# A change to a kernel

A Trainium2 kernel in raw Bass. Each change is traced through the code before it is run; then its result is given, and at the end why.

## The inputs

From the reference program:

~~~python
D_MODEL = 1024
BATCH = 1
SEQ = 256
DEPTH = 2
HEAD_DIM = 64
MIX_WIDTH = D_MODEL
N_HEADS_A = (MIX_WIDTH // 2) // (2 * HEAD_DIM)
DV_A = 2 * HEAD_DIM
N_HEADS_B = (MIX_WIDTH // 2) // HEAD_DIM
DILATED_PATTERNS = ((128, 1), (512, 4), (2048, 16))
N_HEADS_C = (MIX_WIDTH // 2) // HEAD_DIM
MOBA_BLOCK = 256
MOBA_TOPK = 3
MOBA_Q_CHUNK = 16
N_HEADS_D = (MIX_WIDTH // 2) // HEAD_DIM
FORGET_BIAS_INIT = 4.0
Q_BLOCK = 128
NUM_BUCKETS = 32
MAX_DISTANCE = 128
N_BIAS_HEADS = max(N_HEADS_A + N_HEADS_B, N_HEADS_C)
D_FF = -(-8 * D_MODEL // (3 * 256)) * 256
LN_EPS = 1e-5
DEEPNORM_ALPHA = (2 * DEPTH) ** 0.25
DEEPNORM_BETA = (8 * DEPTH) ** -0.25
ATTN_SCALE = HEAD_DIM ** -0.5
AB_SIZES = [N_HEADS_A * 2 * HEAD_DIM, N_HEADS_A * 2 * HEAD_DIM, N_HEADS_A * DV_A,
            N_HEADS_B * HEAD_DIM, N_HEADS_B * HEAD_DIM, N_HEADS_B * HEAD_DIM]
CD_SIZES = [N_HEADS_C * HEAD_DIM] * 3 + [N_HEADS_D * HEAD_DIM] * 3 + [N_HEADS_D]
IN_AB = sum(AB_SIZES)
def setup_inputs(seed=0):
    out = dict(first_inputs(seed))
    for name, value in second_inputs(seed + 1).items():
        if name != "x":
            out[name + "_2"] = value
    return out
def setup_inputs(seed=0):
    import zlib
    import numpy as np
    out = dict(_drawn_inputs(seed))
    spreads = {}
    factors = {'b_ada': 2.987,
     'diff_subln_g': 8.0,
     'forget_b': 24.696,
     'ssd_conv_b_2': 3.359,
     's5_a_re_2': 64.0,
     's5_b_re_2': 2.892,
     's5_b_im_2': 2.887,
     's5_c_re_2': 2.883,
     's5_c_im_2': 2.886,
     's5_b_glu_2': 8.0,
     'attn_q_norm_2': 8.0,
     'attn_k_norm_2': 8.0,
     'attn_rel_bias_2': 8.0,
     'pool_scale_2': 3.12}
    for name, (base, spread) in spreads.items():
        noise = np.random.default_rng([zlib.crc32(name.encode()), seed]).standard_normal(out[name].shape)
        drawn = base * np.exp(spread * noise) if base else spread * noise
        out[name] = jnp.asarray(drawn.astype(out[name].dtype))
    for name, factor in factors.items():
        out[name] = (out[name] * factor).astype(out[name].dtype)
    return out
~~~

## The kernel

This version passes the check below. Parts that the changes do not touch are left out, as marked.

~~~python
from contextlib import ExitStack
import numpy as np
import concourse.bass as bass
from concourse import mybir
F32 = mybir.dt.float32
F32R = mybir.dt.float32r
BF16 = mybir.dt.bfloat16
ACT = mybir.ActivationFunctionType
ALU = mybir.AluOpType
AX = mybir.AxisListType
P = 128
T = 256
TT = T // P
D = 1024
KC = D // P
# ... lines 16 to 38 left out
TR = {n: i for i, n in enumerate(["ab", "o_ab", "ff0", "cd", "o_cd", "ff1", "f1a", "even", "o_even", "f2a", "f1b",
# ... lines 40 to 42 left out
LO0 = USED0 = EVAC0 = 3
C_FF1, C_MIX, C_FF2, C_CONVB, C_CONVW, C_SSDN, C_GLUB, C_PSCALE, C_S5D, C_SUBLN, C_QN, C_KN = (
    0, 16, 32, 48, 56, 88, 92, 96, 100, 104, 105, 106)
NCOL = 107
# ... lines 47 to 61 left out
    add = np.stack([causal] * 4 + [dilated] * 8 + [causal] * 8).astype(np.float32)
# ... lines 63 to 68 left out
def build_program(nc, a, out):
    ctx = ExitStack()
    with ctx:
# ... lines 72 to 75 left out
        bank = [ctx.enter_context(nc.psum_tensor(f"bank{i}", [P, 512], F32)) for i in range(8)]
# ... lines 77 to 80 left out
        t32 = sb("t32", [P, KC, T])
        hH = sb("hH", [P, KC, T], F32R)
        hL = sb("hL", [P, KC, T], F32R)
        mix = sb("mix", [P, 10368])
# ... lines 85 to 87 left out
        ident = sb("ident", [P, P])
        ones = sb("ones", [P, P])
        zeros = sb("zeros", [P, 640], BF16)
        cols = sb("cols", [P, NCOL])
        colC = sb("colC", [P, 48])
        adaC = sb("adaC", [P, 2, 32])
        lower = sb("lower", [P, P])
        upper = sb("upper", [P, P])
        silc = sb("silc", [P, KC])
# ... lines 97 to 103 left out
        rowR = sb("rowR", [P, T])
# ... lines 105 to 113 left out
        qT = carve(mix, 0, KC, T)
        kT = carve(mix, 2048, KC, T)
        v = carve(mix, 4096, TT, D)
        bias = carve(mix, 6144, 12, T)
        sW = carve(mix, 9216, 2, 384)
        sil = carve(mix, 0, TT, UC)
        act = carve(mix, 512, TT, UC)
        tF = carve(mix, 1024, KC, T)
        ada_raw = carve(late, 0, 2, KC * 512)
# ... lines 123 to 129 stand in the diff
              "odd": (carve(late, 4096, 512), carve(late, 4608, 256))}
        late_acc = [carve(mix, at, 512) for at in (3072, 3584, 8192, 8704)]
        ada_b = carve(late, 9216, 2, 512)
        first_b = gate1[:].rearrange("p a (b c) -> p (a b) c", c=512)
        raw_full = [sem(f"raw_full{i}") for i in range(RING)]
        ada_full = [sem(f"ada_full{i}") for i in range(2)]
        hi_ready, lo_ready, unit_used = sem("hi_ready"), sem("lo_ready"), sem("unit_used")
        proj_evac = sem("proj_evac")
        ada_step = [sem(f"ada_step{i}") for i in range(2)]
        ada_mm = [sem(f"ada_mm{i}") for i in range(2)]
        ada_out = [sem(f"ada_out{i}") for i in range(2)]
        nat_ready, tr_done, t32_ready, t32_odd, th_ready, tl_ready = (
            sem(s) for s in ("nat_ready", "tr_done", "t32_ready", "t32_odd", "th_ready", "tl_ready"))
# ... lines 143 to 151 left out
        setup_in, toep_out, toep_in, out_done = (sem(s) for s in ("setup_in", "toep_out", "toep_in", "out_done"))
        events = {}
        def ev(name):
            if name not in events:
                events[name] = sem("e_" + name)
            return events[name]
# ... lines 158 to 183 left out
        def toep_tile(row, heads):
            return bass.AP(toep, row * TOEP, [[1, P], [TOEP, heads], [1, T]])
# ... lines 186 to 192 left out
        PAIR0 = {"ab": 0, "cd": 8, "odd": 16}
        def copies(name, p):
            return {"ab": p if p <= 4 else 2 * p - 4, "cd": 12 + 2 * p, "odd": 28 + 2 * p}[name]
        def shared_values(name, p):
            return name == "ab" and p < 4
# ... lines 198 to 204 stand in the diff
        SUM_BANK = {n: (4, 5, 6, 7) if n in ("o_ab", "o_cd") else (0, 1, 4, 5) if n == "o_even" else (0, 1, 2, 3) for n in SUMS}
        O_BANK = (4, 5, 0, 1)
        BUSY = {"ff0": (5, 9), "cd": (2, 5), "ff1": (5, 9), "f1a": (2, 9), "even": (0, 6)}
        BUSY_BANK = {n: 4 if n in ("ff0", "ff1") else 0 for n in TR}
# ... lines 209 to 218 left out
        ones_col = ones[:, 0:1]
# ... lines 220 to 226 left out
        lam = carve(small, 64, 8)
# ... lines 228 to 231 left out
        neg_lam = small[:, 138:139]
# ... lines 233 to 240 left out
        SET = 6144
        rows = mix[0:NCOL, SET:SET + P]
# ... lines 243 to 486 left out
        def even_act(act_e, A, step, split_py, row_copy, upper_part):
# ... lines 488 to 490 left out
            def first_tap(k):
                act_e.wait_ge(proj_evac, u0 + k + 1 + EVAC0)
                for c in (2 * k, 2 * k + 1):
                    last = A(xbcT[:, c, :], xpad[:, c, 0:T], ACT.Identity, scale=cols[:, C_CONVW + c:C_CONVW + c + 1],
                             bias=cols[:, C_CONVB + c:C_CONVB + c + 1])
# ... lines 496 to 592 left out
        def even_dve(dve, step, split_py, lower_part):
            TTn, TS, STT = dve.tensor_tensor, dve.tensor_scalar, dve.scalar_tensor_tensor
# ... lines 595 to 843 left out
        def odd_act(act_e, A, step, split_py, row_copy, pair_probs, pair_copy, pair_out, pair_direct):
# ... lines 845 to 878 left out
            for g, c in enumerate((2, 3, 6, 7)):
                last = A(t32[:, c, :], bank[6 + g // 2][:, (g % 2) * T:(g % 2) * T + T], ACT.Copy,
                         scale=cols[:, C_PSCALE + g:C_PSCALE + g + 1])
# ... lines 882 to 905 left out
        def odd_dve(dve, step, split_py, pair_maxima, pair_normalise, lower_parked, lower_direct):
            TTn, TS = dve.tensor_tensor, dve.tensor_scalar
# ... lines 908 to 992 left out
        def _(sp):
            def unit(slot, n, src):
                sp.wait_ge(lo_ready, n + (LO0 - RING + 1))
                dst, half = raw[:, slot, :].rearrange("p (k c) -> p k c", k=src.shape[1]), src.shape[1] // 2
                for k in (0, half):
                    sp.dma_start(dst[:, k:k + half, :], src[:, k:k + half, :]).then_inc(raw_full[slot], 16)
# ... lines 999 to 1006 left out
            def straight(name, units, first=0):
                for u, src in enumerate(units[first:], first):
                    n = START[name] + u
                    unit(n % RING, n, src)
            def ffn(name):
                wg, g0, wu, u0, wd = ffn_w[name]
                n0 = START[name]
                def gate_up(slot, n, half, c0):
                    sp.wait_ge(lo_ready, n + (LO0 - RING + 1))
                    dst = raw[:, slot, :].rearrange("p (k c) -> p k c", c=2 * UC)
                    for at, w, first in ((0, wg, g0), (UC, wu, u0)):
                        src = w[D // 2 * half:D // 2 * half + D // 2, bass.ds(c0 + first, UC)].rearrange("(k p) c -> p k c", p=P)
                        sp.dma_start(dst[:, :, at:at + UC], src).then_inc(raw_full[slot], 16)
                gate_up(n0 % RING, n0, 0, 0)
                gate_up((n0 + 1) % RING, n0 + 1, 1, 0)
                with sp.Fori(1, FC - 1) as i:
                    n = i * 3 + (n0 - 1)
                    gate_up((n0 + 2) % RING, n, 0, i * UC)
                    gate_up((n0 + 3) % RING, n + 1, 1, i * UC)
                    unit((n0 + 4) % RING, n + 2, row_unit(wd, i * UC - UC))
                gate_up((n0 + 29) % RING, n0 + 29, 0, FF - UC)
# ... lines 1028 to 1053 stand in the diff
            straight("o_cd", [row_unit(o_w["o_cd"], UC * u) for u in range(4)])
            ffn("ff1")
            ffn("f1a")
            straight("even", [col_unit(a["even_w_in_2"][0], c) for c in EVEN_COLS])
            straight("o_even", [row_unit(o_w["o_even"], UC * u) for u in range(4)])
            ffn("f2a")
            ffn("f1b")
            straight("odd", [col_unit(a["odd_w_in_2"][0], c) for c in ODD_COLS])
            straight("o_odd", [row_unit(o_w["o_odd"], UC * u) for u in (2, 3, 0, 1)])
            ffn("f2b")
            for n, (tt, h) in enumerate(((0, 0), (0, 1), (1, 0), (1, 1))):
                c = slice(512 * h, 512 * h + 512)
                sp.wait_ge(ev("x_final"), n + 1)
                sp.dma_start(out[0][P * tt:P * tt + P, c], x[:, tt, c]).then_inc(out_done, 16)
            sp.wait_ge(out_done, 64)
        @block.gpsimd
        def _(pool):
# ... lines 1071 to 1073 left out
            def ada(l, slot, c0, used):
                pool.wait_ge(ada_step[slot], used)
                pool.dma_start(ada_b[0:1, slot, :], a["b_ada"][l:l + 1, bass.ds(c0, 512)]).then_inc(ada_full[slot], 16)
                pool.dma_start(ada_raw[:, slot, :].rearrange("p (k c) -> p k c", k=KC),
                               a["w_ada"][l][:, bass.ds(c0, 512)].rearrange("(k p) c -> p k c", p=P))\
                    .then_inc(ada_full[slot], 16)
            def late_halves(l, c0, used):
                rows = ada_raw[:, 1, :].rearrange("p (k c) -> p k c", k=KC)
                src = a["w_ada"][l][:, bass.ds(c0, 512)].rearrange("(k p) c -> p k c", p=P)
                pool.wait_ge(ada_step[1], used + 44)
                pool.dma_start(ada_b[0:1, 1, :], a["b_ada"][l:l + 1, bass.ds(c0, 512)]).then_inc(ada_full[1], 16)
                pool.dma_start(rows[:, 0:KC // 2, :], src[:, 0:KC // 2, :]).then_inc(ada_full[1], 16)
                pool.wait_ge(ada_step[1], used + 48)
                pool.dma_start(rows[:, KC // 2:KC, :], src[:, KC // 2:KC, :]).then_inc(ev("late_half"), 16)
# ... lines 1088 to 1098 left out
            pool.wait_ge(ev("toep_rows"), 2)
            pool.dma_start(toep.ap()[0:20, :], toepA).then_inc(toep_out, 16)
# ... lines 1101 to 1110 stand in the diff
            ada(0, 1, 3584, 24)
            ada(0, 0, 2560, 24)
            ada(0, 1, 4096, 32)
# ... lines 1114 to 1118 left out
            def load_ln(l, n):
                pool.dma_start(lnv[:, 0, :], a["ln_g"][l, n:n + 1, :].to_broadcast([P, D])).then_inc(ln_loaded, 16)
                pool.dma_start(lnv[:, 1, :], a["ln_b"][l, n:n + 1, :].to_broadcast([P, D])).then_inc(ln_loaded, 16)
            for l in range(2):
                pool.wait_ge(nat_ready, 2 * TR[("o_ab", "o_cd")[l]] + 2)
# ... lines 1124 to 1126 left out
                if l == 0:
                    pool.dma_start(bias[:, 0:8, :], toep_tile(12, 8)).then_inc(toep_in, 16)
# ... lines 1129 to 1238 left out
        def _(act_e):
# ... lines 1240 to 1247 left out
            def split_py(n):
                split(n % RING, n, n // RING + 1)
            def ada_evac(slot, cnt, gdst=None, cdst=None, b=None):
                act_e.wait_ge(ada_mm[slot], cnt + 2)
                if gdst is not None:
                    A(gdst, bank[b or 7][:], ACT.Copy, bias=1.0).then_inc(ada_out[slot], 1)
                else:
                    A(cdst, bank[b or (0, 3)[slot]][:, 0:4], ACT.Copy).then_inc(ada_out[slot], 1)
            def upper_part(name, g):
                if name in T32_ODD and g % 2:
                    act_e.wait_ge(t32_odd, T32_ODD[name] + g // 2 + 1)
                else:
                    act_e.wait_ge(t32_ready, T32[name] + (g // 2 if name in T32_ODD else g) + 1)
                A(hH[:, 2 * g:2 * g + 2, :], t32[:, 2 * g:2 * g + 2, :], ACT.Copy).then_inc(th_ready, 1)
# ... lines 1262 to 1290 left out
            def transposed(name, scale=None, offset=0.0, groups=4, direct=False):
                for g in range(groups):
                    if not direct:
                        if g % 2 == 0:
                            act_e.wait_ge(tr_done, TRD[name] + g + 2)
                            for c in (2 * g + 2, 2 * g + 3):
                                last = A(t32[:, c, :], bank[TURN_BANK[name][1 + g]][:, (c % 2) * T:(c % 2) * T + T], ACT.Identity,
                                         scale=scale(c), bias=offset(c) if offset else 0.0)
                            last.then_inc(t32_odd, 1)
                        upper_part(name, g)
                        continue
                    act_e.wait_ge(tr_done, TRD[name] + g + 1)
                    order = backwards if name == "o_odd" else blocks
                    for c in (2 * g, 2 * g + 1):
                        last = A(blocks(hH[:, c, :]), order(bank[TURN_BANK[name][g]][:, (c % 2) * T:(c % 2) * T + T]), ACT.Copy,
                                 scale=scale(c) if scale else 1.0)
                    last.then_inc(th_ready, 1)
            def mixer(name, o, l):
# ... lines 1309 to 1319 left out
                def upper_turned(g):
                    act_e.wait_ge(tr_done, TRD[o] + g + 1)
                    for c in (2 * g, 2 * g + 1):
                        last = A(blocks(hH[:, c, :] if g else aH[:, c, :]), backwards(bank[O_BANK[g]][:, (c % 2) * T:(c % 2) * T + T]), ACT.Copy,
                                 scale=cols[:, C_SUBLN:C_SUBLN + 1])
# ... lines 1325 to 1501 left out
            def normed_piece(name, e, tt, half):
                g = 2 * tt + half
                act_e.wait_ge(tr_done, TRD[name] + g + 1)
                for k in range(4):
                    c = 4 * half + k
                    last = A(tF[:, c, tt * P:tt * P + P], bank[TURN_BANK[name][g]][:, k * P:k * P + P], ACT.Identity,
                             scale=lnS[:, e, c:c + 1], bias=lnS[:, e, 8 + c:9 + c])
# ... lines 1509 to 1529 left out
            def rms_pieces(name, early):
                for tt in range(TT):
                    square(name, tt)
                    for half in range(2):
                        act_e.wait_ge(t32_ready, T32[name] + 2 * tt + half + 1)
                        upper_piece(tt, half)
                    split_py(early if tt == 0 else START[name] + 2)
            def square(name, tt):
                if name == "f1a":
                    act_e.wait_ge(ev("x_done"), 7 + tt)
                else:
                    act_e.wait_ge(nat_ready, 2 * TR[name] + tt + 1)
                step(A(junk, x[:, tt, :], ACT.Square, scale=1.0 / 32.0, accum_out=xss[:, tt:tt + 1]))
                A(std[:, tt:tt + 1], xss[:, tt:tt + 1], ACT.Sqrt, bias=eps_rms).then_inc(ssq_ready, 1)
            def rms_turned(name, scale, direct):
                square(name, 0)
                split_py(START[name] + 1)
                transposed(name, scale, direct=direct)
                square(name, 1)
                split_py(START[name] + 2)
            def row_copy(name):
                act_e.wait_ge(row_mm, ROW[name] + 1)
                A(rowR[:], bank[7][:, T:2 * T], ACT.Copy).then_inc(row_ready, 1)
# ... lines 1553 to 1563 stand in the diff
                            (C_GLUB, a["s5_b_glu_2"]), (C_PSCALE, a["pool_scale_2"]), (C_SUBLN, a["diff_subln_g"])):
                n = int(np.prod(src.shape)) // P
                load(rows[at:at + n, :], src.rearrange("a (k p) -> (a k) p", p=P))
            load(rows[C_S5D:C_S5D + 4, :], a["s5_d_2"][0].rearrange("(m g) i -> m (g i)", m=4))
            for at, src in ((C_QN, a["attn_q_norm_2"]), (C_KN, a["attn_k_norm_2"])):
                load(rows[at:at + 1, 0:HD], src)
                load(rows[at:at + 1, HD:P], src)
            load(rowC[0:16, :], a["s5_a_re_2"][0].rearrange("(n g) p -> n (g p)", g=2))
            load(rowC[16:32, :], a["s5_a_im_2"][0].rearrange("(n g) p -> n (g p)", g=2))
# ... lines 1573 to 1590 stand in the diff
            for l, (p, o, f) in enumerate((("ab", "o_ab", "ff0"), ("cd", "o_cd", "ff1"))):
                joined = lambda at, e: (lambda c: lnS[:, e, at + c:at + c + 1])
# ... lines 1593 to 1598 left out
                if l == 0:
                    root(1, 0)
                    root(1, 1)
                    act_e.wait_ge(ada_mm[1], 15)
                    A(adaC[:, 1, 16:32], bank[1][:, 0:16], ACT.Copy).then_inc(ada_out[1], 1)
# ... lines 1604 to 1625 left out
        def _(dve):
            step = Chain(dve, v_step)
            TTn, TS, STT = dve.tensor_tensor, dve.tensor_scalar, dve.scalar_tensor_tensor
            def split(slot, n):
# ... lines 1630 to 1632 left out
                TTn(wL[:, slot, :], raw[:, slot, :], wH[:, slot, :].bitcast(F32), ALU.subtract).then_inc(lo_ready, 1)
            def split_py(n):
                split(n % RING, n)
            def split_quarters(n):
                dve.wait_ge(hi_ready, n + 1)
                for half, done in enumerate((ev("lo_half"), lo_ready)):
                    at = slice(UNIT // 2 * half, UNIT // 2 * half + UNIT // 2)
                    TTn(wL[:, n % RING, at], raw[:, n % RING, at], wH[:, n % RING, at].bitcast(F32), ALU.subtract).then_inc(done, 1)
            def ada(slot, cnt, first=None):
                if first is None:
                    dve.wait_ge(ada_full[slot], cnt * 32 - 32)
                dve.wait_ge(ada_mm[slot], cnt + 1)
                acc = ada_acc[:, slot, :]
                rows_b = ada_b[:, slot, :] if first is None else first_b[:, first, :]
                for k in range(KC):
                    if (first, k) == (0, 0):
                        dve.wait_ge(ev("ada_quarter"), 16)
                    elif first is not None and (first, k) in ((0, 2), (0, 4), (1, 0), (1, 4), (2, 0), (2, 4), (3, 0), (3, 4)):
                        dve.wait_ge(ev(f"ada_in{first}{2 * k // KC}"), 16)
                    src = ada_raw[:, slot, 512 * k:512 * k + 512] if first is None else first_raw[first][2 * k // KC][:, k % (KC // 2), :]
                    if k:
                        dve.wait_ge(ada_step[slot], cnt * 8 + k)
                    STT(acc, src, silc[:, k:k + 1], rows_b if k == 0 else acc, ALU.mult, ALU.add)\
                        .then_inc(ada_step[slot], 1)
            def ada_some(slot, cnt, lo, hi):
                if lo == 0:
                    dve.wait_ge(ada_full[slot], cnt * 32 - 32)
                    dve.wait_ge(ada_mm[slot], cnt + 1)
                acc = ada_acc[:, slot, :]
                for k in range(lo, hi):
                    if (slot, cnt, k) == (1, 5, 4):
                        dve.wait_ge(ev("late_half"), 16)
                    if k:
                        dve.wait_ge(ada_step[slot], cnt * 8 + k)
                    STT(acc, ada_raw[:, slot, 512 * k:512 * k + 512], silc[:, k:k + 1], ada_b[:, slot, :] if k == 0 else acc,
                        ALU.mult, ALU.add).then_inc(ada_step[slot], 1)
            def late_half(b, half, held=None):
                if half:
                    dve.wait_ge(ev("late_half"), b * 16 + 32)
                else:
                    dve.wait_ge(ada_full[1], b * 32 + 160)
                    if held is None:
                        dve.wait_ge(ada_mm[1], b + 7)
                acc = ada_acc[:, 1, :] if held is None else held
                for k in range(4 * half, 4 * half + 4):
                    if k:
                        dve.wait_ge(ada_step[1], b * 8 + (48 + k))
                    STT(acc, ada_raw[:, 1, 512 * k:512 * k + 512], silc[:, k:k + 1], ada_b[:, 1, :] if k == 0 else acc,
                        ALU.mult, ALU.add).then_inc(ada_step[1], 1)
            def lower_part(r, g):
                dve.wait_ge(th_ready, 4 * r + g + 1)
                TTn(hL[:, 2 * g:2 * g + 2, :], t32[:, 2 * g:2 * g + 2, :], hH[:, 2 * g:2 * g + 2, :].bitcast(F32),
                    ALU.subtract).then_inc(tl_ready, 1)
            def transposed(name, scale=None, offset=None, whole=True, groups=4, direct=False):
                r, base = TR[name], TRD[name]
                if direct:
                    for g in range(groups):
                        dve.wait_ge(th_ready, 4 * r + g + 1)
                        for c in (2 * g, 2 * g + 1):
                            src, upper_c = bank[TURN_BANK[name][g]][:, (c % 2) * T:(c % 2) * T + T], hH[:, c, :].bitcast(F32)
                            if scale:
                                last = STT(hL[:, c, :], src, scale(c), upper_c, ALU.mult, ALU.subtract)
                            else:
                                last = TTn(blocks(hL[:, c, :]), backwards(src), blocks(upper_c), ALU.subtract)
                        last.then_inc(tl_ready, 1)
                    return
                if whole:
                    dve.wait_ge(tr_done, base + groups)
                for g in range(groups):
                    if g % 2 and groups == 4:
                        lower_part(r, g - 1)
                        continue
                    dve.wait_ge(tr_done, base + g + 1)
                    for c in (2 * g, 2 * g + 1):
                        src, dst = bank[TURN_BANK[name][g]][:, (c % 2) * T:(c % 2) * T + T], t32[:, c, :]
                        sc = scale(c) if scale else None
                        if offset:
                            last = TS(dst, src, sc, offset(c), ALU.mult, ALU.add)
                        elif sc is not None:
                            last = TS(dst, src, sc, None, ALU.mult)
                        else:
                            last = dve.tensor_copy(dst, src)
                    last.then_inc(t32_ready, 1)
                    if g:
                        lower_part(r, g - 1)
                lower_part(r, groups - 1)
            def pair_maxima(name, p, banks):
# ... lines 1720 to 1723 left out
                for m, (_, _, _, _, b, _) in enumerate(HEADS[name][2 * p:2 * p + 2]):
# ... lines 1725 to 1728 left out
                    for tt, (lo, hi, bb) in enumerate(((0, 128, b0), (128, 384, b1))):
                        last = dve.tensor_tensor_reduce(out=sW[:, m, lo:hi], in0=bank[banks[m]][:, lo:hi], in1=bb,
                                                        scale=-1.0, scalar=3.0e38, op0=ALU.add, op1=ALU.min,
# ... lines 1732 to 1751 left out
            def mixer(name, o, l):
# ... lines 1753 to 1763 left out
                def forget(s):
                    if s == 1:
# ... lines 1766 to 1769 left out
                        STT(F8[0], F8[1], -1.0, F8[1], ALU.mult, ALU.min).then_inc(ev("fd_abs"), 1)
# ... lines 1771 to 1777 left out
                    elif s == 4:
                        s5_angle()
                    elif s == 5:
                        dve.wait_ge(ev("forget_hi"), 1)
                        TTn(F8L[:, 0:128], F8[3][:, 0:128], F8H[:, 0:128].bitcast(F32), ALU.subtract)
                        TTn(F8L[:, 128:384], F8[3], F8H[:, 128:384].bitcast(F32), ALU.subtract).then_inc(ev("forget_lo"), 1)
                split_py(n0 + 3)
# ... lines 1785 to 1790 stand in the diff
                            split_py(n0 + 4)
                    else:
                        pair_normalise(name, p)
                    if l == 0 and s == 10:
                        sq = qT[:, 0:4, :].rearrange("p (a k) t -> p a (k t)", a=TT)
# ... lines 1796 to 1978 left out
            def rms_piece(name, tt, half, gain):
# ... lines 1980 to 1982 left out
                TTn(tF[:, c, t], bank[TURN_BANK[name][g]][:].rearrange("p (k t) -> p k t", k=4), by, ALU.mult).then_inc(t32_ready, 1)
            def rms_pieces(y, name, gain):
                residual_half(y, 0, 0)
                residual_half(y, 0, 1).then_inc(nat_ready, 1)
# ... lines 1987 to 1990 left out
                residual_half(y, 1, 1).then_inc(nat_ready, 1)
# ... lines 1992 to 2000 left out
            def row_scale(name, tt):
                dve.wait_ge(ssq_ready, 2 * RMS[name] + tt + 1)
                last = dve.reciprocal(rstd[:, tt:tt + 1], std[:, tt:tt + 1])
                if name in ROW:
                    step(last)
                    last = TS(diag[:, tt, :], ident[:], rstd[:, tt:tt + 1], None, ALU.mult)
                last.then_inc(diag_ready, 1)
            def rms_turned(name, scale, direct):
                transposed(name, scale, direct=direct, whole=False)
                split_py(START[name] + 1)
# ... lines 2011 to 2029 stand in the diff
            step(dve.memset(toepE[:, 383:384], 0.0))
            dve.tensor_copy(toepE[:, 128:383], relrow[:, 255:0:-1]).then_inc(ev("toep_rows"), 1)
            dve.tensor_tensor_reduce(out=lamrow[:, 0:64], in0=lamrow[:, 0:64], in1=lamrow[:, 64:128], scale=1.0,
# ... lines 2033 to 2045 stand in the diff
            dve.wait_ge(ev("cols_tr"), 1)
            dve.tensor_copy(lnC[:], bank[2][:, 176:240])
            dve.tensor_copy(colC[:], bank[2][:, 128:176]).then_inc(ev("cols_ready"), 1)
# ... lines 2049 to 2064 stand in the diff
            def s5_angle():
                dve.wait_ge(ev("s5_dt"), 1)
                step(TTn(th, dt, ai, ALU.mult))
                step(TS(t10, th, 1.0 / (2.0 * np.pi), ROUND_MAGIC, ALU.mult, ALU.add))
                step(TS(t10, t10, ROUND_MAGIC, None, ALU.subtract))
                step(STT(r, t10, -TWO_PI_PARTS[0], th, ALU.mult, ALU.add))
                step(STT(r, t10, -TWO_PI_PARTS[1], r, ALU.mult, ALU.add))
                step(STT(r, t10, -TWO_PI_PARTS[2], r, ALU.mult, ALU.add))
                step(TS(r, r, 3.1415925, -3.1415925, ALU.min, ALU.max))
                step(TTn(th, dt, ar, ALU.mult))
                dve.sem_inc(ev("s5_angle"), 1)
# ... lines 2076 to 2154 left out
        def _(pe):
# ... lines 2156 to 2185 left out
            def part(slot, n, dst, tokens, lo, hi, name=None):
                if lo == 0:
                    pe.wait_ge(lo_ready, n + (LO0 + 1))
                H, L = (w[:, slot, :].rearrange("p (k c) -> p k c", k=KC) for w in (wH, wL))
                for half, k in (by_pairs() if name else by_halves())[lo:hi]:
                    at, out_c = slice(half * P, half * P + P), slice(half * T, half * T + T)
                    if name and half == 0 and k % 2 == 0:
                        pe.wait_ge(tl_ready, 4 * TR[name] + k // 2 + 1)
                    if tokens:
                        pairs = ((hH[:, k, at], H[:, k, :]), (hH[:, k, at], L[:, k, :]), (hL[:, k, at], H[:, k, :]))
                    else:
                        pairs = ((H[:, k, at], hH[:, k, :]), (H[:, k, at], hL[:, k, :]), (L[:, k, at], hH[:, k, :]))
                    for i, (w, z) in enumerate(pairs):
                        last = mm(dst[:, out_c], w, z, start=opens(name, half, k, i), stop=(k == KC - 1 and i == 2), skip_group_check=True)
                if hi == 2 * KC:
                    last.then_inc(unit_used, 1)
# ... lines 2202 to 2228 left out
            def ada(l, slot, cnt, gate, b=None):
                pe.wait_ge(ada_step[slot], cnt * 8 + 8)
                pe.wait_ge(ada_out[slot], cnt + 1)
                acc = ada_acc[:, slot, :]
                if gate:
                    mm(bank[b or 7][:], ones[:], acc, start=True, stop=True).then_inc(ada_mm[slot], 1)
                else:
                    b = bank[b or (0 if slot == 0 else 3)]
                    for u in range(4):
                        last = mm(b[:, u:u + 1], acc[:, u * P:u * P + P], ones_col, start=True, stop=True)
                    last.then_inc(ada_mm[slot], 1)
            def keep_busy(b, count):
                for _ in range(count):
                    mm(bank[b][:], zeros[:, 0:128], zeros[:, 128:640], start=True, stop=True, skip_group_check=True)
# ... lines 2243 to 2257 left out
            def transposed(name):
                busy = BUSY[name] if name in BUSY else (0, 0)
                if name in ("ab", "cd"):
                    keep_busy(TURN_BANK[name][0], busy[0])
                    turn_tile(name, 0)
                if name == "cd":
                    held_columns()
                turn_tile(name, 1)
                keep_busy(BUSY_BANK[name], busy[1])
                if name == "cd":
                    pe.wait_ge(ada_out[1], 12)
# ... lines 2269 to 2332 left out
            def mixer(name, o, l):
                n0, u0, G0 = START[name], PROJ[name], PAIR0[name]
                def dense(lo, hi):
                    for u in range(12):
                        first, end = max(lo - 16 * u, 0), min(hi - 16 * u, 16)
                        if first >= end:
                            continue
                        if first == 0:
                            pe.wait_ge(proj_evac, u0 + u + EVAC0 - 2)
                        part((n0 + u) % RING, n0 + u, bank[4 + u % 3], u % 3 == 2, first, end, None if u else name)
# ... lines 2343 to 2356 left out
                def turn_o(g):
# ... lines 2358 to 2362 left out
                    last.then_inc(tr_done, 1)
                def out_half(u, tt, sides=(0, 1)):
                    n = n0 + 12 + u
                    if tt == 0:
                        pe.wait_ge(tl_ready, 4 * TR[o] + u + 1)
                        pe.wait_ge(lo_ready, n + (LO0 + 1))
                    high, low = (aH, aL) if l == 0 and u == 0 else (hH, hL)
                    if (l, u, tt) == (0, 0, 0):
                        rows_half(n % RING, high, low, 0, 0, True, False, o, (0,))
                        pe.wait_ge(tl_ready, 4 * TR[o] + 2)
                        sides = (1,)
                    last = rows_half(n % RING, high, low, 2 * u, tt, u == 0, u == 3, o, sides)
                    if tt == 1 and sides[-1] == 1:
# ... lines 2376 to 2387 stand in the diff
                        if p >= 1:
                            turn(p - 1)
                        scores(p)
                    elif p >= 1:
# ... lines 2392 to 2399 left out
                    if l == 0 and s in (6, 8, 11):
                        pe.wait_ge(ada_out[0 if s == 8 else 1], 5 if s == 11 else 4)
# ... lines 2402 to 2405 left out
                if l == 0:
                    pe.wait_ge(ada_out[0], 5)
                evacuated(11)
                out_half(0, 1)
                if l == 0:
                    ada_turn(*ADA_TURN[l][13], 2)
                    pe.wait_ge(ada_out[1], 6)
# ... lines 2413 to 2426 left out
            def ffn(name, after=None, with_ada=False):
# ... lines 2428 to 2557 left out
                rows_half(a_slot, aH, aL, 0, 1, False, False, None, (1,)).then_inc(unit_used, 1)
# ... lines 2559 to 2563 left out
                rows_half(b_slot, hH, hL, 0, 1, False, True, None, (1,)).then_inc(unit_used, 1)
# ... lines 2565 to 2572 left out
            def drive_weights(r):
# ... lines 2574 to 2578 left out
                for i in range(4):
                    f = 4 * r + i
                    last = pe.transpose(bank[7][:, i * P:i * P + P], SD[:, f // 16, f % 16, :], ident[:])
                last.then_inc(ev("sd_tr"), 1)
            def ada_late(b):
                pe.wait_ge(ada_step[1], b * 8 + 56)
                pe.wait_ge(ada_out[1], b + 7)
# ... lines 2586 to 2613 stand in the diff
                mixer(p, o, l)
                ffn(f, with_ada=(l == 0))
            for l, (f1, p, o, f2) in enumerate((("f1a", "even", "o_even", "f2a"), ("f1b", "odd", "o_odd", "f2b"))):
                ffn(f1, p)
                transposed(p)
                if l == 0:
                    even_pe(pe, mm, cols_unit, part, rows_half, rows_last, narrow, row_bc, keep_busy, turn_tile)
# ... lines 2621 to 2638 left out
~~~

## The check

Each version is built for the chip and then run in the instruction-level simulator with its race detector on. The run must end, and the outputs must be finite and agree with the reference within bounds. A version can fail by a data race, a semaphore race, a deadlock, NaN or inf, wrong values, a read of memory that it has not written, or a refusal by the build. The simulator fills memory that was never written with NaN and refuses most reads of bytes that still belong to an earlier tile. The race detector takes semaphore waits and drains, with what follows from them, as order. Queue order serves between TensorE's matmuls and transposes, except in the row-tile case below; on another engine it does not order a compute instruction's write after an earlier compute instruction's read, whatever the distance. It also counts as data races, when nothing orders them, two engines on one PSUM bank and 32-partition quadrant, reads included; two matmuls from different row tiles of one tiling mode into one bank and quadrant; and two Pool instructions in which different Q7 cores both read or both write the same 16 partitions, the cores being counted from each operand's start partition. A wait on an engine's compute instruction covers its earlier compute instructions. Most reads of SBUF or PSUM bytes last written under another tensor's name are refused, padding included.

## Change 1, to the kernel above

~~~diff
--- before.py
+++ after.py
@@ -123,7 +123,9 @@
         ada_acc = carve(late, 8192, 2, 512)
         first_raw = [[z.rearrange("p (k c) -> p k c", c=512) for z in halves] for halves in
                      ((ada_raw[:, 0, 0:2048], ada_raw[:, 0, 2048:4096]), (ada_raw[:, 1, 0:2048], ada_raw[:, 1, 2048:4096]),
-                      (mix[:, 0:2048], mix[:, 2048:4096]), (t32[:].rearrange("p k t -> p (k t)"), mix[:, 4096:6144]))]
+                      (mix[:, 0:2048], mix[:, 2048:4096]), (ada_raw[:, 0, 0:2048], ada_raw[:, 0, 2048:4096]))]
+        FIRST = (2, 0, 3, 1)
+        silz = rowR[:].rearrange("p (k m) -> p k m", m=32)
         lnv = carve(mix, 4096, 2, D)
         gate1 = sb("gate1", [P, 2, D])
         pW = {"ab": (gate1[:, 1, 0:512], gate1[:, 1, 512:768]), "cd": (carve(late, 4096, 512), carve(late, 4608, 256)),
@@ -198,7 +200,7 @@
         LEAD, STEPS = 36, 13
         PARKED = {"ab": {4: 2}, "cd": {p: p for p in range(5)}, "odd": {0: 0}}
         TURN_BANK = {n: (0, 1, 2, 3) if n in ("ff0", "ff1") else (2, 3, 6, 7) if n == "f2a" else (4, 6, 5, 7) if n in FFN
-                     else (4, 5, 6, 7) for n in TR}
+                     else (4, 5, 1, 7) if n == "ab" else (4, 5, 6, 7) for n in TR}
         GU_BANK, ACT_BANK = (4, 5), 6
         def gu_bank(name, i, tt):
             return 7 if name == "f1a" and isinstance(i, int) and (i, tt) == (1, 0) else GU_BANK[tt]
@@ -1028,26 +1030,23 @@
                 gate_up((n0 + 30) % RING, n0 + 30, 1, FF - UC)
                 unit((n0 + 31) % RING, n0 + 31, row_unit(wd, FF - 2 * UC))
                 unit((n0 + 32) % RING, n0 + 32, row_unit(wd, FF - UC))
-            def first_ada(b):
+            def first_piece(i):
                 for half in range(2):
-                    k, at = (2 if (b, half) == (0, 0) else 0), KC // 2 * half
-                    src = a["w_ada"][0][P * (at + k):P * at + D // 2, 512 * b:512 * b + 512]
-                    sp.dma_start(first_raw[b][half][:, k:KC // 2, :], src.rearrange("(k p) c -> p k c", p=P))\
-                        .then_inc(ev(f"ada_in{b}{half}"), 16)
-            def first_quarter():
-                src = a["w_ada"][0][0:2 * P, 0:512]
-                sp.dma_start(first_raw[0][0][:, 0:2, :], src.rearrange("(k p) c -> p k c", p=P)).then_inc(ev("ada_quarter"), 16)
+                    rows, c0 = D // 2 * half, 512 * FIRST[i]
+                    src = a["w_ada"][0][rows:rows + D // 2, c0:c0 + 512]
+                    sp.dma_start(first_raw[i][half], src.rearrange("(k p) c -> p k c", p=P)).then_inc(ev(f"ada_in{i % 3}{half}"), 16)
             sp.dma_start(rows_c, a["c"].rearrange("o (k p) -> (o k) p", p=P)).then_inc(ev("first_in"), 16)
             sp.dma_start(ident[:], a["k_ident"]).then_inc(ev("first_in"), 16)
-            first_quarter()
-            first_ada(0)
-            first_ada(1)
-            first_ada(2)
-            first_ada(3)
+            first_piece(0)
+            sp.dma_start(x[:], a["x"][0].rearrange("(a p) d -> p a d", p=P)).then_inc(ev("x_in"), 16)
             ab_units = [col_unit(a["w_in_ab"][0], 1536 * (u // 6) + 256 * (u // 3 % 2) + 512 * (u % 3)) for u in range(12)]
             straight("ab", ab_units[0:1])
-            sp.dma_start(x[:], a["x"][0].rearrange("(a p) d -> p a d", p=P)).then_inc(ev("x_in"), 16)
-            straight("ab", ab_units, 1)
+            first_piece(1)
+            straight("ab", ab_units[0:2], 1)
+            first_piece(2)
+            sp.wait_ge(ev("first_sum"), 1)
+            first_piece(3)
+            straight("ab", ab_units, 2)
             straight("o_ab", [row_unit(o_w["o_ab"], UC * u) for u in range(4)])
             ffn("ff0")
             qkv("cd", a["w_in_cd"][0])
@@ -1101,10 +1100,10 @@
             pool.dma_start(toep.ap()[20:28, :], toepE).then_inc(toep_out, 16)
             pool.wait_ge(toep_out, 32)
             pool.wait_ge(ev("cols_tr"), 1)
-            pool.wait_ge(ev("x_in"), 16)
-            pool.dma_start(bias[:, 0:12, :], toep_tile(0, 12)).then_inc(toep_in, 16)
-            pool.wait_ge(ada_step[1], 16)
             pool.wait_ge(raw_full[2], 32)
+            pool.dma_start(bias[:, 0:4, :], toep_tile(0, 4)).then_inc(toep_in, 16)
+            pool.dma_start(bias[:, 4:12, :], toep_tile(4, 8)).then_inc(ev("toep_more"), 16)
+            pool.wait_ge(ev("first_sum"), 4)
             ada(0, 1, 3072, 16)
             pool.wait_ge(unit_used, USED0 + 3)
             ada(0, 0, 2048, 16)
@@ -1553,11 +1552,13 @@
             def load(dst, src):
                 act_e.dma_start(dst, src).then_inc(ev("rows_in"), 16)
             act_e.wait_ge(ev("first_b_zero"), 1)
-            act_e.dma_start(first_b[0:1, 0, :], a["b_ada"][0:1, 0:512]).then_inc(ev("first_b0"), 16)
+            act_e.dma_start(first_b[0:1, 0, :], a["b_ada"][0:1, 0:512]).then_inc(ev("first_b"), 16)
             act_e.wait_ge(ev("first_b_zero"), 2)
             act_e.dma_start(first_b[0:1, 1:4, :].rearrange("p a c -> p (a c)"), a["b_ada"][0:1, 512:2048]).then_inc(ev("first_b"), 16)
             step(A(small[:, 139:140], eps_ln, ACT.Silu))
             act_e.wait_ge(ev("c_cols"), 1)
+            act_e.wait_ge(ev("consts"), 1)
+            A(silz[:, :, 0], bank[0][:, 0:8], ACT.Silu).then_inc(ev("silc"), 1)
             A(silc[:], bank[0][:, 0:8], ACT.Silu).then_inc(ev("silc"), 1)
             for at, src in ((C_FF1, a["ffn1_norm_2"]), (C_MIX, a["mix_norm_2"]), (C_FF2, a["ffn2_norm_2"]),
                             (C_CONVB, a["ssd_conv_b_2"]), (C_CONVW, a["ssd_conv_w_2"][0]), (C_SSDN, a["ssd_norm_2"]),
@@ -1573,18 +1574,30 @@
             load(rowL[0:32, :], a["ln_g"].rearrange("l n (k p) -> (l n k) p", p=P))
             load(rowL[32:64, :], a["ln_b"].rearrange("l n (k p) -> (l n k) p", p=P))
             load(dt2, a["s5_log_dt_2"][0].rearrange("(n g) -> n g", g=2))
-            def first_ada(b):
-                ada_evac(b % 2, b // 2, cdst=adaC[:, 0, 4 * b:4 * b + 4])
-            first_ada(0)
+            def first_out(i):
+                b = FIRST[i]
+                act_e.wait_ge(ev("first_cols"), i + 1)
+                A(adaC[:, 0, 4 * b:4 * b + 4], bank[0][:, 16 + 4 * i:20 + 4 * i], ACT.Copy, bias=1.0 if b >= 2 else 0.0)\
+                    .then_inc(ev("first_out"), 1)
+            def first_turned(h):
+                act_e.wait_ge(ev("first_out"), 2 * h + 2)
+                act_e.wait_ge(tr_done, 2 * h + 2)
+                for c in (4 * h + 2, 4 * h + 3):
+                    last = A(t32[:, c, :], bank[TURN_BANK["ab"][2 * h + 1]][:, (c % 2) * T:(c % 2) * T + T], ACT.Identity,
+                             scale=adaC[:, 0, 8 + c:9 + c], bias=adaC[:, 0, c:c + 1])
+                last.then_inc(t32_odd, 1)
+                upper_part("ab", 2 * h)
+                upper_part("ab", 2 * h + 1)
+            first_out(0)
+            split_py(0)
+            first_out(1)
+            first_turned(0)
+            split_py(1)
             act_e.wait_ge(ev("lam_part"), 1)
             A(lam[0:1, 2:4], lam[0:1, 0:2], ACT.Exp).then_inc(ev("lam_part"), 1)
-            first_ada(1)
-            first_ada(2)
-            split_py(0)
-            first_ada(3)
-            act_e.wait_ge(ev("scale_ready"), 1)
-            transposed("ab", lambda c: adaC[:, 0, 8 + c:9 + c], lambda c: adaC[:, 0, c:c + 1])
-            split_py(1)
+            first_out(2)
+            first_out(3)
+            first_turned(1)
             split_py(2)
             act_e.wait_ge(ev("cols_ready"), 2)
             e = 0
@@ -1785,6 +1798,8 @@
                 dve.wait_ge(toep_in, (16, 32)[l])
                 for s in range(STEPS):
                     p = s // 2
+                    if (l, s) == (0, 8):
+                        dve.wait_ge(ev("toep_more"), 16)
                     if s % 2 == 0:
                         pair_maxima(name, p, (0, 1))
                         if s == 0:
@@ -2011,19 +2026,33 @@
                 row_scale(name, 0)
                 row_scale(name, 1)
                 split_py(START[name] + 2)
-            for s, k in ((lo_ready, LO0), (unit_used, USED0), (proj_evac, EVAC0), (nat_ready, 2), (ada_mm[0], 1),
-                         (ada_mm[1], 1), (ada_out[0], 1), (ada_out[1], 1)):
+            for s, k in ((lo_ready, LO0), (unit_used, USED0), (proj_evac, EVAC0), (nat_ready, 2), (ada_mm[0], 3),
+                         (ada_mm[1], 3), (ada_out[0], 3), (ada_out[1], 3), (ada_step[0], 16), (ada_step[1], 16)):
                 dve.sem_inc(s, k)
+            dve.memset(rowR[:], 0.0).then_inc(ev("consts"), 1)
+            dve.memset(zeros[:], 0.0).then_inc(ev("consts"), 1)
             dve.memset(first_b[:, 0, :], 0.0)
             dve.memset(eps_ln, LN_EPS).then_inc(ev("first_b_zero"), 1)
             dve.memset(first_b[:, 1:4, :], 0.0).then_inc(ev("first_b_zero"), 1)
             dve.memset(ones[:], 1.0)
             dve.memset(eps_rms, RMS_EPS)
-            dve.memset(zeros[:], 0.0).then_inc(ev("consts"), 1)
-            dve.memset(ada_b[:], 0.0)
-            dve.wait_ge(ev("silc"), 1)
-            dve.wait_ge(ev("first_b0"), 16)
-            ada(0, 0, 0)
+            dve.memset(ada_b[:], 0.0).then_inc(ev("consts"), 1)
+            def first_acc(i):
+                dve.wait_ge(ev("first_sum"), i + 1)
+                if i >= 2:
+                    dve.wait_ge(ev("first_cols"), i - 1)
+                TTn(ada_acc[:, i % 2, :], bank[3][:], first_b[:, FIRST[i], :], ALU.add).then_inc(ev("first_acc"), 1)
+            def first_turned(h):
+                dve.wait_ge(ev("first_out"), 2 * h + 2)
+                dve.wait_ge(tr_done, 2 * h + 1)
+                for c in (4 * h, 4 * h + 1):
+                    last = TS(t32[:, c, :], bank[TURN_BANK["ab"][2 * h]][:, (c % 2) * T:(c % 2) * T + T], adaC[:, 0, 8 + c:9 + c],
+                              adaC[:, 0, c:c + 1], ALU.mult, ALU.add)
+                last.then_inc(t32_ready, 1)
+                lower_part(TR["ab"], 2 * h)
+                lower_part(TR["ab"], 2 * h + 1)
+            dve.wait_ge(ev("first_b"), 32)
+            first_acc(0)
             dve.wait_ge(ev("toep_mm"), 1)
             TTn(toepA, bank[1][0:20, 0:TOEP], addc, ALU.add).then_inc(ev("toep_rows"), 1)
             dve.tensor_copy(toepE[:, 0:128], relrow[:, 256:257].to_broadcast([8, 128]))
@@ -2033,13 +2062,14 @@
                                      scalar=0.0, op0=ALU.mult, op1=ALU.add, accum_out=lam[0:1, 0:1])
             dve.tensor_tensor_reduce(out=lamrow[:, 128:192], in0=lamrow[:, 128:192], in1=lamrow[:, 192:256], scale=1.0,
                                      scalar=0.0, op0=ALU.mult, op1=ALU.add, accum_out=lam[0:1, 1:2]).then_inc(ev("lam_part"), 1)
-            dve.wait_ge(ev("first_b"), 16)
-            ada(1, 0, 1)
+            split_py(0)
+            first_acc(1)
+            first_turned(0)
             dve.wait_ge(setup_in, 16 * SETUP_LOADS)
             dve.wait_ge(ev("rows_in"), 16 * ROW_LOADS)
             dve.tensor_copy(rowC[32:48, :].rearrange("n (g p) -> n g p", g=2), dt2.unsqueeze(2).to_broadcast([16, 2, HD]))\
                 .then_inc(ev("dt_rows"), 1)
-            ada(0, 1, 2)
+            split_py(1)
             dve.wait_ge(ev("lam_part"), 2)
             step(TTn(lam[0:1, 4:5], lam[0:1, 3:4], lam[0:1, 2:3], ALU.subtract))
             TS(lam[0:1, 5:6], lam[0:1, 4:5], -LAMBDA_INIT, None, ALU.add).then_inc(ev("lam_part"), 1)
@@ -2049,16 +2079,11 @@
             step(dve.tensor_copy(cols[:], bank[2][:, 0:NCOL]))
             TS(cols[:, C_SUBLN:C_SUBLN + 1], cols[:, C_SUBLN:C_SUBLN + 1], 1.0 - LAMBDA_INIT, None, ALU.mult)
             TS(cols[:, C_QN:C_QN + 1], cols[:, C_QN:C_QN + 1], ATTN_SCALE, None, ALU.mult).then_inc(ev("cols_ready"), 1)
-            ada(1, 1, 3)
-            split_py(0)
-            dve.wait_ge(ada_out[0], 3)
-            dve.wait_ge(ada_out[1], 3)
-            step(TS(adaC[:, 0, 8:16], adaC[:, 0, 8:16], 1.0, None, ALU.add))
-            dve.sem_inc(ev("scale_ready"), 1)
-            transposed("ab", lambda c: adaC[:, 0, 8 + c:9 + c], lambda c: adaC[:, 0, c:c + 1], whole=False)
+            first_acc(2)
+            first_acc(3)
+            first_turned(1)
             dve.wait_ge(ev("lam_part"), 4)
-            dve.tensor_copy(neg_lam, bank[1][:, 384:385])
-            split_py(1)
+            dve.tensor_copy(neg_lam, bank[0][:, 400:401])
             split_py(2)
             ar, ai = colC[:, 0:16], colC[:, 16:32]
             co, si, fr, fi, mag, t5, dt, th, r, sh, t10, t11 = (s5c[:, n, :] for n in range(12))
@@ -2376,12 +2401,17 @@
                         last.then_inc(unit_used, 1)
                 def ada_turn(slot, cnt, b):
                     ada(l, slot, cnt, slot == 0, b)
-                dense(0, 16)
+                if l == 0:
+                    first_half(0, 8)
+                    first_half(1, 8)
+                    dense(32, LEAD)
+                else:
+                    dense(0, 16)
                 if l == 1:
                     pe.wait_ge(t32_ready, T32["cd"] + 2)
                     pe.wait_ge(t32_odd, T32_ODD["cd"] + 2)
                     narrow(0).then_inc(ev("fd_mm"), 1)
-                dense(16, LEAD)
+                    dense(16, LEAD)
                 for s in range(STEPS):
                     p = s // 2
                     if s % 2 == 0:
@@ -2586,28 +2616,64 @@
                 for u in range(4):
                     last = mm(bank[7][:, u:u + 1], ada_acc[:, 1, u * P:u * P + P], ones_col, start=True, stop=True)
                 last.then_inc(ada_mm[1], 1)
+            def first_half(u, lo):
+                part(u, u, bank[4 + u], False, lo, lo + 8, "ab")
+            def first_sums(i, busy):
+                for half in range(2):
+                    pe.wait_ge(ev(f"ada_in{i % 3}{half}"), 16 * (i // 3 + 1))
+                    if i and half == 0:
+                        pe.wait_ge(ev("first_acc"), i)
+                    for j in range(4):
+                        last = mm(bank[3][32 * j:32 * j + 32, :], silz[:, 4 * half + j, :], first_raw[i][half][:, j, :],
+                                  start=(half == 0), stop=(half == 1), skip_group_check=True)
+                    keep_busy(6, busy[half])
+                last.then_inc(ev("first_sum"), 1)
+            def first_cols(i):
+                pe.wait_ge(ev("first_acc"), i + 1)
+                for u in range(4):
+                    last = mm(bank[0][:, 16 + 4 * i + u:17 + 4 * i + u], ada_acc[:, i % 2, u * P:u * P + P], ones_col,
+                              start=True, stop=True)
+                last.then_inc(ev("first_cols"), 1)
             pe.wait_ge(ev("first_in"), 32)
             pe.transpose(bank[0][:, 0:8], rows_c, ident[0:8, 0:8]).then_inc(ev("c_cols"), 1)
-            pe.wait_ge(ev("consts"), 1)
+            pe.wait_ge(ev("consts"), 2)
+            keep_busy(6, 4)
+            pe.wait_ge(ev("silc"), 1)
+            first_sums(0, (4, 0))
+            pe.wait_ge(ev("consts"), 3)
             pe.wait_ge(ev("table_in"), 16 * 6)
             mm(bank[1][0:20, 0:TOEP], table, onehot, start=True, stop=True).then_inc(ev("toep_mm"), 1)
-            ada(0, 0, 0, False)
-            ada(0, 1, 0, False)
+            first_cols(0)
+            pe.wait_ge(ev("toep_rows"), 1)
+            pe.wait_ge(ev("x_in"), 16)
+            for tt in range(TT):
+                for k in range(KC):
+                    at = (k % 2) * T + tt * P
+                    last = pe.transpose(bank[TURN_BANK["ab"][k // 2]][:, at:at + P], x[:, tt, k * P:k * P + P], ident[:])
+                    if tt and k % 2:
+                        last.then_inc(tr_done, 1)
+            keep_busy(6, 12)
+            first_sums(1, (8, 0))
+            keep_busy(6, 3)
+            first_cols(1)
+            keep_busy(6, 10)
+            first_half(0, 0)
+            first_half(1, 0)
             pe.wait_ge(ev("rows_in"), 16 * ROW_LOADS)
             pe.wait_ge(ev("dt_rows"), 1)
             pe.transpose(bank[2][:, 0:NCOL], rows, ident[0:NCOL, 0:NCOL])
             pe.transpose(bank[2][:, 176:240], rowL, ident[0:64, 0:64])
             pe.transpose(bank[2][:, 128:176], rowC, ident[0:48, 0:48]).then_inc(ev("cols_tr"), 1)
-            ada(0, 0, 1, False)
-            pe.wait_ge(ev("toep_rows"), 1)
-            keep_busy(1, 16)
-            ada(0, 1, 1, False)
-            pe.wait_ge(ev("x_in"), 16)
-            transposed("ab")
+            first_sums(2, (0, 0))
+            keep_busy(6, 3)
+            first_cols(2)
             pe.wait_ge(ev("lam_part"), 3)
-            mm(bank[1][:, 384:385], ones[0:1, :], lam[0:1, 5:6], start=True, stop=True).then_inc(ev("lam_part"), 1)
-            pe.wait_ge(ada_out[0], 3)
-            keep_busy(0, 4)
+            mm(bank[0][:, 400:401], ones[0:1, :], lam[0:1, 5:6], start=True, stop=True).then_inc(ev("lam_part"), 1)
+            keep_busy(6, 6)
+            first_sums(3, (8, 0))
+            keep_busy(6, 3)
+            first_cols(3)
+            keep_busy(6, 10)
             for l, (p, o, f) in enumerate((("ab", "o_ab", "ff0"), ("cd", "o_cd", "ff1"))):
                 if l == 1:
                     transposed(p)
~~~

### Trace

1. Hunks in order.
- Carves: `first_raw[3]` moves to `ada_raw[:, 0]`, shared with piece 0; `FIRST = (2, 0, 3, 1)`; `silz` is `rowR` viewed [P, 8, 32].
- `TURN_BANK["ab"]` becomes (4, 5, 1, 7).
- SP: `first_piece(i)` increments `ada_in{i % 3}{half}`; `x` loads earlier; piece 3 waits `first_sum >= 1`.
- Pool: bias load splits into `toep_in` and `toep_more`; waits `raw_full[2]`, `first_sum >= 4`.
- ACT: both `first_b` loads go to one semaphore; Silu into `silz[:, :, 0]`; `silc` is incremented twice.
- ACT: `first_out` and `first_turned` read bank 0 and banks 5, 7.
- DVE mixer: waits `toep_more` at s = 8.
- DVE prologue: `ada_*` preloads of 3 and 16; `consts` counts to 3; `first_acc` reads bank 3.
- DVE: `split_py` reorder, `neg_lam` from `bank[0][:, 400:401]`.
- PE mixer: `first_half(0/1, 8)`, `dense(32, LEAD)`.
- PE prologue: `first_sums` (bank 3), `first_cols` (bank 0), `keep_busy(6, ...)`, inline transposes, `first_half(0/1, 0)`.

2. `silz`. `dve.memset(rowR[:], 0.0).then_inc(ev("consts"), 1)` is met by ACT's `wait_ge(ev("consts"), 1)` before the Silu writes column 0. PE waits `silc >= 1`, which that Silu posts. All bytes are written under `rowR` before the matmul reads them. In `first_sums`, block j goes to partitions 32j..32j+31 with k = j and k = 4 + j. Each group sits in its own quadrant, and the Trainium skill's "PSUM — Partial Sum Buffer" says groups in different quadrants of a bank are independent. Row 32j holds the sum and the other rows hold 0. `first_b` is nonzero on partition 0 only, so the `ones_col` sum adds the bias once. The arithmetic is right.

3. `first_raw` reuse. Piece 3 overwrites `ada_raw[:, 0]` after `sp.wait_ge(ev("first_sum"), 1)`, posted by the last matmul of `first_sums(0)`. PE waits `ada_in0h >= 16` for i = 0 and `>= 32` for i = 3 (`16 * (3 // 3 + 1)`). The second increment is issued only after the first wait has passed, so the count is unambiguous. Pool's `first_sum >= 4` frees both slots for later loads.

4. Bank 3 and `ada_acc`. `first_acc(i)` waits `first_sum >= i + 1`; `first_sums(i)` waits `first_acc >= i` before overwriting. For i = 2 and 3, `first_cols >= 1` and `>= 2` free slot `i % 2`. The lines order both buffers.

5. Bank 0, first trip. PE order is transpose to `[:, 0:8]`, `silc >= 1`, then `first_cols(0)` writing columns 16..19 on all 128 partitions. ACT issues two reads of `bank[0][:, 0:8]`: the `silz` Silu (silc = 1) and `A(silc[:], bank[0][:, 0:8], ACT.Silu)` (silc = 2). Does any wait before `first_cols(0)` cover the second read?
- PE waits `silc >= 1`, which covers only the first Silu. It also waits `ada_in00`, `ada_in01`, `consts >= 3`, `table_in` and `first_acc >= 1`.
- `first_acc(0)` on DVE waits `first_b >= 32` and `first_sum >= 1`. The `first_b` DMAs are issued on ACT before both Silus, so they say nothing about either.
- The old `dve.wait_ge(ev("silc"), 1)` is removed.
- The `table_in` loads are left out; no printed line ties them to the second Silu.
ACT's second read and PE's write are then two engines on bank 0 in the same quadrants, with no printed order between them.

6. Bank 0, trip 1. `first_out(0)` waits `first_cols >= 1` and reads columns 16..19. `first_cols(1)` writes columns 20..23. PE waits in between are `toep_rows`, `x_in`, `ada_in1h`, `first_acc >= 1` and `first_acc >= 2`. DVE runs `split_py(0)` before `first_acc(1)`; ACT runs `first_out(0)` and then `split_py(0)`. The DVE `split` waits lie in left-out lines 1630 to 1632. The printed `split_quarters` waits `hi_ready >= n + 1`, so a chain through `hi_ready` is likely but not shown. This step is not counted as a fault.

7. Bank 0, trips 2 and 3.
- `first_out(1)` precedes `first_turned(0)`, whose `upper_part` posts `th_ready`. `lower_part` then posts `tl_ready`, and `first_half(0, 0)` waits on it. `first_cols(2)` is therefore after `first_out(1)`.
- After `first_cols(2)` (columns 24..27), ACT's `first_out(2)` waits `first_cols >= 3` and reads bank 0.
- PE goes on with `pe.wait_ge(ev("lam_part"), 3)` and `mm(bank[0][:, 400:401], ...)`. `lam_part` counts 1 (DVE), 2 (ACT Exp, issued before `first_out(2)`), 3 (DVE TS before `first_acc(2)`). None follows `first_out(2)`. The matmul writes all four quadrants of bank 0 while ACT may be reading it.
- `first_cols(3)` waits `first_acc >= 4`. `first_acc(3)` waits `first_sum >= 4` and `first_cols >= 2`, with only `first_acc(2)` before it on DVE. PE's prologue never waits on `first_out`, so columns 28..31 are also written unordered against `first_out(2)`.
The same skill page states that different addresses in one bank and quadrant still collide. Every line between these accesses is printed, and none orders them.

8. `neg_lam`. DVE reads `bank[0][:, 400:401]` after `first_turned(1)`, which waits `first_out >= 4`, and after `lam_part >= 4`. ACT's reads and `first_cols(3)` are done by then, so this read is ordered.

9. Turn banks.
- `keep_busy(6, ...)` touches bank 6, which "ab" no longer uses.
- Bank 1 transposes wait `toep_rows >= 1`, DVE's read of bank 1.
- `tr_done` rises at tt = 1 for k = 1, 3, 5, 7, giving 1..4 for banks 4, 5, 1, 7. DVE h = 0 reads bank 4 at 1, ACT reads bank 5 at 2; h = 1 reads banks 1 and 7 at 3 and 4.
- `first_half(0, 0)` writes bank 4 after `tl_ready`, which follows DVE's read of bank 4. `first_half(1, 0)` writes bank 5 after `tl_ready` of group 1, which follows `t32_odd`. This holds if `by_pairs()` puts k = 0..3 in its first eight entries; that function is left out, as is `opens`.

10. Scale and shift. h = 0 needs `adaC` columns 8..11 and 0..3, from b = 2 and 0, which are `FIRST[0:2]`. h = 1 needs 12..15 and 4..7, from b = 3 and 1. `bias=1.0 if b >= 2` replaces the removed add. The preloads of 3 and 16 match two finished trips per slot (1 + 2, and 2 × 8).

11. Deadlock. SP issues unit 1 with `lo_ready >= n + (LO0 - RING + 1)`; `RING` is left out. Pieces 0 to 2 wait on no PE event. Piece 3 needs `first_sum >= 1`, which of the pieces depends only on piece 0. `first_half(1, 0)` needs DVE's `split_py(1)`, which follows `rows_in` and `first_turned(0)`; neither needs later PE work. No cycle appears in the printed lines.

12. Weighing. Values, shapes and counts hold. The faults are PSUM bank 0 conflicts between ACT and PE. The earliest is the second Silu against `first_cols(0)` (step 5), subject to the unseen `table_in` loads. The `lam` matmul and `first_cols(3)` against `first_out(2)` (step 7) lack an order in fully printed code, and the detector judges by waits. The forecast is a data race reported on bank 0 in the prologue.

Verdict before the run: it fails with a data race (chance of passing: 6 in 100).

### Result

The version failed with a data race.

~~~text
PsumBankConflict: PSUM bank conflict (core 0): PE WRITE(bank0) and the earlier Activation READ(bank0) both use PSUM bank 0, partitions 0-31, and nothing orders them: the earlier instruction is Activation instruction #5 and engine PE is only synchronized with Activation instructions through #4.
Prior Instruction I-1236 : ACT Activation out=[dt.float32@s_silc_set:[[8, 128], [1, 8]]] in=[dt.float32@bank0_set:[[512, 128], [1, 8]], 0, 1, 0] func=ActivationFunctionType.Silu  update:S[e_silc]++1
Current Instruction I-4844 :  PE Matmult wait:S[e_first_acc]>=1 out=[dt.float32@bank0_set+16:[[512, 128], [1, 1]]] in=[dt.float32@s_ones_set:[[128, 128], [1, 1]], dt.float32@s_late_set+8192:[[10240, 128], [1, 128]]] start_tensor_calc=True stop_tensor_calc=True tile_size=(128, 128) tile_position=(0, 0) 
~~~

## Trying a fix

Step 5 found this: ACT #5, I-1236, is the `silc` Silu reading `bank0`; I-4844 is `first_cols(0)`, whose PE order reaches ACT #4, the `silz` Silu. PE must wait for `silc` 2, and for each `first_out` before overwriting bank 0, the slip of steps 6 and 7.

~~~diff
--- before.py
+++ after.py
@@ -2631,4 +2631,8 @@
             def first_cols(i):
                 pe.wait_ge(ev("first_acc"), i + 1)
+                if i:
+                    pe.wait_ge(ev("first_out"), i)
+                else:
+                    pe.wait_ge(ev("silc"), 2)
                 for u in range(4):
                     last = mm(bank[0][:, 16 + 4 * i + u:17 + 4 * i + u], ada_acc[:, i % 2, u * P:u * P + P], ones_col,
@@ -2669,4 +2673,5 @@
             first_cols(2)
             pe.wait_ge(ev("lam_part"), 3)
+            pe.wait_ge(ev("first_out"), 3)
             mm(bank[0][:, 400:401], ones[0:1, :], lam[0:1, 5:6], start=True, stop=True).then_inc(ev("lam_part"), 1)
             keep_busy(6, 6)
~~~

Every PE write to bank 0 in the prologue now follows the ACT read before it: `silc` 2 for trip 0, `first_out` i for later trips, and 3 for the `lam` matmul. Each awaited copy needs only PE work already issued, so no cycle appears in printed code. The counters gain no increments. What remains is a fault in left-out lines, such as `opens` or `by_pairs`, or another conflict hidden by the first; a pass is more likely than not. Chance of passing: 77 in 100.

The patched version passed the check.

The pass confirms that the reported pair is ordered and that no other fault stops the check; no chip ran the patched version. The patch cures the fault. It gives up PE's freedom to run ahead of the `silc` Silu and of ACT's copies. No run tested the `first_out` waits alone. The try calls step 6 a slip, which is not shown: the waits on `first_out` 1 and 2 may repeat an order that other waits already give. The `lam` matmul could instead stand between the waits and the matmuls of `first_cols(3)`, so that one wait on `first_out` 3 served both; after that call it would be unordered against the read of `first_out(3)`. That form was not run.

## Why change 1 failed

The deciding rule is per bank and 32-partition quadrant, reads included, so disjoint columns do not help; the message and the Trainium skill's "PSUM — Partial Sum Buffer" both state it.

Before the change the `silc` Silu was the only increment, and `dve.wait_ge(ev("silc"), 1)` preceded `ada(0, 0, 0)`, whose `ada_step` count gated PE's write to bank 0. The change removed that wait.

On a chip an overlap raises `PSUM_COLLISION` and can corrupt the read, per that page. An overlap is likely rare, since `first_sums(0)` and `first_acc(0)` lie between; not run.

The trace in hindsight. Step 5 decided it and named the reported pair. Its open doubt is settled: the left-out `table_in` loads give no order, since PE is synchronized only through #4.

Step 9 is false in "bank 6, which "ab" no longer uses": only its turn banks dropped 6, and `dense` still writes `bank[4 + u % 3]`, bank 6 for u = 2, 5, 8, 11.

Step 6 rested on the left-out `split` waits and stays open. Step 9 rested on the left-out `by_pairs()`, step 11 on `RING`. The first point of step 7 holds without `by_pairs()`: `first_half(1, 0)` waits for the `lo_ready` of DVE's `split_py(1)`, which follows DVE's wait on `first_out` 2. The conflicts of step 7 were not reported, the failing run stopping earlier; alone they are not run, and the patched version orders both.

To carry over. When a change adds a second increment to a semaphore, recount every wait on it and see which instruction each count now covers. For each new matmul into a PSUM bank, find the wait, or chain of waits, that orders it after every earlier ScalarE or VectorE read or write of that bank and quadrant, and before every later one, even at other columns.
